# A change to a kernel

A Trainium2 kernel in Tile. Each change is traced through the code before it is run; then its result is given, and at the end why.

## The inputs

From the reference program:

~~~python
D_MODEL = 1024
BATCH = 1
SEQ = 512
DEPTH = 2
HEAD_DIM = 64
A_GROUPS = ((128, 1), (512, 4), (2048, 16))
A_HEADS_PER_GROUP = 4
A_HEADS = A_HEADS_PER_GROUP * len(A_GROUPS)
A_WIDTH = A_HEADS * HEAD_DIM
B_HEADS = D_MODEL // HEAD_DIM
B_WIDTH = B_HEADS * HEAD_DIM
N_A = DEPTH // 2
N_B = DEPTH - N_A
D_FF = 2816
CONV_W = 3
ROPE_DIM = HEAD_DIM // 4
ROPE_THETA = 500000.0
BLK = 128
EPS = 1e-6
NEG = -1e30
kernel_name = "yoco_dilated_fox_convffn_trunk"
_drawn_inputs = setup_inputs
def setup_inputs(seed: int = 0) -> dict:
    key = jax.random.key(seed)
    ks = jax.random.split(key, 14)
    def nrm(k, shape, fan_in):
        return jax.random.normal(k, shape, jnp.float32) * fan_in ** -0.5
    return {
        "x": jax.random.normal(ks[0], (BATCH, SEQ, D_MODEL), jnp.float32),
        "norm_gains": 1.0 + 0.05 * jax.random.normal(ks[1], (DEPTH, 4, D_MODEL), jnp.float32),
        "w_qkv_a": nrm(ks[2], (N_A, D_MODEL, 3 * A_WIDTH), D_MODEL),
        "w_o_a": nrm(ks[3], (N_A, A_WIDTH, D_MODEL), A_WIDTH),
        "w_q_b": nrm(ks[4], (N_B, D_MODEL, B_WIDTH), D_MODEL),
        "w_o_b": nrm(ks[5], (N_B, B_WIDTH, D_MODEL), B_WIDTH),
        "kv_norm": 1.0 + 0.05 * jax.random.normal(ks[6], (D_MODEL,), jnp.float32),
        "w_kvf": nrm(ks[7], (D_MODEL, 2 * B_WIDTH + B_HEADS), D_MODEL),
        "b_f": 3.0 + 0.5 * jax.random.normal(ks[8], (B_HEADS,), jnp.float32),
        "w_up": nrm(ks[9], (DEPTH, D_MODEL, 2 * D_FF), D_MODEL),
        "conv_w": nrm(ks[10], (DEPTH, CONV_W, 2 * D_FF), CONV_W),
        "conv_b": 0.01 * jax.random.normal(ks[11], (DEPTH, 2 * D_FF), jnp.float32),
        "w_down": nrm(ks[12], (DEPTH, D_FF, D_MODEL), D_FF),
    }
def setup_inputs(seed=0):
    import zlib
    import numpy as np
    out = dict(_drawn_inputs(seed))
    spreads = {}
    factors = {'conv_b': 4.734}
    for name, (base, spread) in spreads.items():
        noise = np.random.default_rng([zlib.crc32(name.encode()), seed]).standard_normal(out[name].shape)
        drawn = base * np.exp(spread * noise) if base else spread * noise
        out[name] = __import__('jax').numpy.asarray(drawn.astype(out[name].dtype))
    for name, factor in factors.items():
        out[name] = (out[name] * factor).astype(out[name].dtype)
    return out
~~~

## The kernel

This version passes the check below.

~~~python
from contextlib import ExitStack
import concourse.bass as bass
import concourse.tile as tile
from concourse import mybir
from concourse.masks import make_identity
from concourse._compat import with_exitstack
F32 = mybir.dt.float32
F32R = mybir.dt.float32r
BF16 = mybir.dt.bfloat16
AF = mybir.ActivationFunctionType
ALU = mybir.AluOpType
D = 1024
T = 512
NB = 4
KD = D // 128
HD = 64
DFF = 2816
NF = DFF // 128
EPS = 1e-6
NEG = -1e30
BIG = 3.0e38
class Weights:
    def __init__(self, nc, raw_pool, new_pair, pieces):
        self.nc, self.raw_pool, self.new_pair, self.pieces = nc, raw_pool, new_pair, pieces
        self.ahead, self.ahead_dma = 4, 2
        self.raw, self.ready = {}, {}
        self.n_dma = self.n_split = self.n_get = 0
    def load(self, n):
        while self.n_dma < min(n, len(self.pieces)):
            raw = self.raw_pool.tile([128, 1024], F32, tag="wraw", name="wraw")
            for dst, src in self.pieces[self.n_dma](raw):
                self.nc.sync.dma_start(dst, src)
            self.raw[self.n_dma] = raw
            self.n_dma += 1
    def split(self, n):
        while self.n_split < min(n, len(self.pieces)):
            self.load(self.n_split + 1 + self.ahead_dma)
            raw = self.raw.pop(self.n_split)
            pair = self.new_pair()
            self.nc.scalar.copy(pair[:, 0], raw)
            self.nc.vector.tensor_tensor(pair[:, 1], raw, pair[:, 0].bitcast(F32), ALU.subtract)
            self.ready[self.n_split] = (pair[:, 0], pair[:, 1])
            self.n_split += 1
    def get(self):
        self.n_get += 1
        self.split(self.n_get + self.ahead - 1)
        return self.ready.pop(self.n_get - 1)
@with_exitstack
def trunk_kernel(ctx, tc, x, norm_gains, w_qkv_a, w_o_a, w_q_b, w_o_b, kv_norm, w_kvf, b_f,
                 w_up, conv_w, conv_b, w_down, rope, out):
    nc = tc.nc
    act, dve, pool, pe, sp = nc.scalar, nc.vector, nc.gpsimd, nc.tensor, nc.sync
    cst = ctx.enter_context(tc.tile_pool(name="cst", bufs=1))
    p8 = ctx.enter_context(tc.tile_pool(name="p8", bufs=17))
    pw = ctx.enter_context(tc.tile_pool(name="pw", bufs=3))
    p4 = ctx.enter_context(tc.tile_pool(name="p4", bufs=6))
    p2 = ctx.enter_context(tc.tile_pool(name="p2", bufs=6))
    sml = ctx.enter_context(tc.tile_pool(name="sml", bufs=6))
    psp = ctx.enter_context(tc.tile_pool(name="psp", bufs=8, space=bass.MemoryType.PSUM))
    def t8(shape, dt=F32, name="t8"):
        return p8.tile(shape, dt, tag="t8", name=name)
    def t4(shape, dt=F32, name="t4"):
        return p4.tile(shape, dt, tag="t4", name=name)
    def t2(shape, dt=F32, name="t2"):
        return p2.tile(shape, dt, tag="t2", name=name)
    def bank(shape, name="bank"):
        return psp.tile(shape, F32, tag="ps", name=name)
    def small(n, name):
        return sml.tile([128, n], F32, tag=name, name=name)
    xv, outv = x[0], out[0]
    def cols(w, k0, nk, c0, nc_):
        return w[k0 * 128:(k0 + nk) * 128, c0:c0 + nc_].rearrange("(k p) c -> p k c", p=128)
    wqkv = w_qkv_a[0]
    pieces = []
    def add(f):
        pieces.append(f)
    for g in range(3):
        for s in range(4):
            def f(raw, g=g, s=s):
                v = raw.rearrange("p (k c) -> p k c", k=2)
                return [(v[:, :, 0:256], cols(wqkv, 2 * s, 2, g * 256, 256)),
                        (v[:, :, 256:512], cols(wqkv, 2 * s, 2, 768 + g * 256, 256))]
            add(f)
    for g in range(3):
        for s in range(2):
            add(lambda raw, g=g, s=s: [(raw.rearrange("p (k c) -> p k c", k=4),
                                        cols(wqkv, 4 * s, 4, 1536 + g * 256, 256))])
    def add_rows(w, n):
        for kc in range(n):
            add(lambda raw, kc=kc: [(raw, w[kc * 128:(kc + 1) * 128, :])])
    def add_cols(w, c):
        add(lambda raw, c=c: [(raw.rearrange("p (k c) -> p k c", k=8), cols(w, 0, 8, c, 128))])
    def add_ffn(l):
        for c in range(NF):
            add_cols(w_up[l], c * 128)
            add_cols(w_up[l], DFF + c * 128)
        add_rows(w_down[l], NF)
    add_rows(w_o_a[0], 6)
    add_ffn(0)
    for c in range(8):
        add_cols(w_kvf, c * 128)
    for hf in range(2):
        for s in range(4):
            add(lambda raw, hf=hf, s=s: [(raw.rearrange("p (k c) -> p k c", k=2),
                                          cols(w_kvf, 2 * s, 2, 1024 + hf * 512, 512))])
    for c in range(8):
        add_cols(w_q_b[0], c * 128)
    add_rows(w_o_b[0], 8)
    add_ffn(1)
    W = Weights(nc, pw, lambda: t8([128, 2, 1024], F32R, name="w"), pieces)
    ctx.enter_context(tc.manual_schedule())
    h = cst.tile([128, NB, D], F32, name="h")
    def load_x(b):
        sp.dma_start(h[:, b, :], xv[b * 128:(b + 1) * 128, :])
    def load_gain(src, name):
        t = t4([128, D], name=name)
        sp.dma_start(t, bass.AP(tensor=src.tensor, offset=src.offset, ap=[[0, 128], [1, D]]))
        return t
    load_x(0)
    W.load(1)
    gain_next = load_gain(norm_gains[0, 0], "gain00")
    W.load(2)
    load_x(1)
    W.load(3)
    rp = t4([128, 8, 32], name="rope")
    sp.dma_start(rp, rope)
    ident = cst.tile([128, 128], F32, name="ident")
    make_identity(nc, ident)
    eps_t = cst.tile([128, 1], F32, name="eps_t")
    dve.memset(eps_t, EPS)
    mask0 = cst.tile([128, 256], F32, name="mask0")
    mask2 = cst.tile([128, 128], F32, name="mask2")
    pool.memset(mask0, 0.0)
    pool.affine_select(mask0[:, 0:128], mask0[:, 0:128], pattern=[[1, 128]], compare_op=ALU.is_ge,
                       fill=NEG, base=0, channel_multiplier=-1)
    pool.affine_select(mask0[:, 128:256], mask0[:, 128:256], pattern=[[-1, 128]], compare_op=ALU.is_ge,
                       fill=NEG, base=0, channel_multiplier=1)
    same = cst.tile([128, 4], F32, name="same")
    dve.tensor_reduce(same, ident.rearrange("p (a c) -> p c a", c=4), axis=mybir.AxisListType.X, op=ALU.add)
    dve.tensor_scalar(same, same, -NEG, NEG, ALU.mult, ALU.add)
    dve.tensor_tensor(mask2.rearrange("p (a c) -> p a c", c=4),
                      mask0[:, 128:256].rearrange("p (a c) -> p a c", c=4),
                      same[:, None, :].to_broadcast([128, 32, 4]), ALU.add)
    sel = cst.tile([4, 4, HD], F32, name="sel")
    pool.memset(sel, 1.0)
    pool.affine_select(sel, sel, pattern=[[-1, 4], [0, HD]], compare_op=ALU.is_equal,
                       fill=0.0, base=0, channel_multiplier=1)
    def mm3(o, ah, al, bh, bl, first, last):
        pe.matmul(o, ah, bh, start=first, stop=False)
        pe.matmul(o, ah, bl, start=False, stop=False)
        pe.matmul(o, al, bh, start=False, stop=last)
    def rstd_of(src, eps_bias):
        sd = small(1, "sd")
        if eps_bias:
            act.activation(sd, src, AF.Sqrt, bias=eps_t)
        else:
            act.activation(sd, src, AF.Sqrt)
        r = small(1, "rs")
        dve.reciprocal(r, sd)
        return r
    def rstd_h(b):
        ss = small(1, "s1")
        junk = t2([128, D], BF16, name="junk")
        act.activation(junk, h[:, b, :], AF.Square, scale=1.0 / 32, accum_out=ss)
        return rstd_of(ss, True)
    H2 = (slice(0, 512), slice(512, 1024))
    def normed(b, r, gain):
        xn = t4([128, D], name="xn")
        for s in H2:
            dve.scalar_tensor_tensor(xn[:, s], h[:, b, s], r, gain[:, s], ALU.mult, ALU.mult)
        return xn
    class Mix:
        def __init__(self, gain):
            self.gain, self.st = gain, {}
        def half(self, b, hf, o):
            if hf == 0:
                self.st[b] = (small(2, "ss"), t4([128, D], name="mix"))
            ss, m = self.st[b]
            junk = t2([128, 512], BF16, name="junk")
            act.activation(junk, o, AF.Square, scale=1.0 / 32, accum_out=ss[:, hf:hf + 1])
            dve.tensor_tensor(m[:, H2[hf]], o, self.gain[:, H2[hf]], ALU.mult)
        def add(self, b):
            ss, m = self.st.pop(b)
            v = small(1, "vr")
            dve.tensor_scalar(v, ss[:, 0:1], ss[:, 1:2], EPS, ALU.add, ALU.add)
            r = rstd_of(v, False)
            dve.scalar_tensor_tensor(h[:, b, :], m, r, h[:, b, :], ALU.mult, ALU.add)
    def new_xT(name):
        hi = [t8([128, 4, T], F32R, name=f"{name}h{i}") for i in range(2)]
        lo = [t8([128, 4, T], F32R, name=f"{name}l{i}") for i in range(2)]
        return hi, lo
    def transpose_in(b, xn, xT):
        for i in range(2):
            pt = bank([128, 4, 128], name="xt_ps")
            for k in range(4):
                pe.transpose(pt[:, k, :], xn[:, (4 * i + k) * 128:(4 * i + k + 1) * 128], ident)
            s = slice(b * 128, b * 128 + 128)
            hi, lo = xT[0][i], xT[1][i]
            act.copy(hi[:, :, s], pt)
            dve.tensor_tensor(lo[:, :, s], pt, hi[:, :, s].bitcast(F32), ALU.subtract)
    def xs(xT, kc, s):
        return xT[0][kc // 4][:, kc % 4, s], xT[1][kc // 4][:, kc % 4, s]
    def feat_mm(w, xT, o, s):
        wh, wl = (t.rearrange("p (k c) -> p k c", k=8) for t in w)
        for kc in range(KD):
            bh, bl = xs(xT, kc, s)
            mm3(o[:, s], wh[:, kc, :], wl[:, kc, :], bh, bl, kc == 0, kc == KD - 1)
    ALL, LO, HI = slice(0, 512), slice(0, 256), slice(256, 512)
    def proj_out(KC, R, get_act, bd, ahead):
        banks = [[bank([128, 512], name="acc") for _ in range(2)] for _ in range(NB)]
        def step(kc, w, b, hf):
            ah, al = get_act(kc)
            s = slice(b * 128, b * 128 + 128)
            mm3(banks[b][hf], ah[:, s], al[:, s], w[0][:, H2[hf]], w[1][:, H2[hf]], kc == 0, kc == KC - 1)
        for kc in range(KC - R):
            w = W.get()
            for b in range(NB):
                for hf in range(2):
                    step(kc, w, b, hf)
        ws = []
        for b in range(NB):
            for hf in range(2):
                for i in range(R):
                    if b == 0 and hf == 0:
                        W.ahead = ahead + R - i
                        ws.append(W.get())
                    step(KC - R + i, ws[i], b, hf)
                bd.half(b, hf, banks[b][hf])
        W.ahead = 4
    class Boundary:
        def __init__(self, gain_mix, gain_next, name):
            self.mix, self.gain_next, self.name = Mix(gain_mix), gain_next, name
            self.xn, self.r = {}, {}
            self.xT = None
        def half(self, b, hf, o):
            self.mix.half(b, hf, o)
            if hf == 0:
                if b >= 2:
                    self.transpose(b - 2)
                if b >= 1:
                    self.norm(b - 1)
            else:
                self.mix.add(b)
        def norm(self, b):
            self.r[b] = rstd_h(b)
            self.xn[b] = normed(b, self.r[b], self.gain_next)
        def transpose(self, b):
            if self.xT is None:
                self.xT = new_xT(self.name)
            transpose_in(b, self.xn.pop(b), self.xT)
    class Final:
        def __init__(self, gain_mix):
            self.mix = Mix(gain_mix)
        def half(self, b, hf, o):
            self.mix.half(b, hf, o)
            if hf:
                self.mix.add(b)
                sp.dma_start(outv[b * 128:(b + 1) * 128, :], h[:, b, :])
    def first_products(bd, n):
        bd.norm(3)
        outs = [bank([128, T], name="first") for _ in range(n)]
        ws = []
        for i, o in enumerate(outs):
            ws.append(W.get())
            feat_mm(ws[i], bd.xT, o, LO)
            if i == 0:
                bd.transpose(2)
            if i == 2:
                bd.transpose(3)
        for w, o in zip(ws, outs):
            feat_mm(w, bd.xT, o, HI)
        return outs
    def load_conv(l):
        rows = t2([44, 4, 128], name="cv_rows")
        for j in range(3):
            sp.dma_start(rows[:, j, :], conv_w[l, j].rearrange("(c p) -> c p", p=128))
        sp.dma_start(rows[:, 3, :], conv_b[l].rearrange("(c p) -> c p", p=128))
        pc = bank([128, 4, 44], name="cv_ps")
        for j in range(4):
            pe.transpose(pc[:, j, :], rows[:, j, :], ident[:44, :44])
        cp = sml.tile([128, 4, 44], F32, tag="conv", name="conv", bufs=2)
        dve.tensor_copy(cp, pc)
        return cp
    def ffn(bd, cp, nxt, ahead):
        hT = [None] * 6
        hs = {}
        def prep(j):
            if j < NF // 2:
                hs[j] = t = t8([128, 2, 2, T], F32R, name="hs")
                src = hT[j // 2][:, 2 * (j % 2):2 * (j % 2) + 2, :]
                act.copy(t[:, 0], src)
                dve.tensor_tensor(t[:, 1], src, t[:, 0].bitcast(F32), ALU.subtract)
        def get_act(kc):
            if kc % 2 == 0 and kc // 2 + 1 not in hs:
                prep(kc // 2 + 1)
            return hs[kc // 2][:, 0, kc % 2], hs[kc // 2][:, 1, kc % 2]
        def post(c, banks):
            bb = t4([128, 2, T], name="bb")
            for s, ch in ((0, c), (1, NF + c)):
                ps = banks[s]
                act.activation(bb[:, s, :], ps, AF.Identity, bias=cp[:, 3, ch:ch + 1], scale=cp[:, 2, ch:ch + 1])
                dve.scalar_tensor_tensor(bb[:, s, 1:], ps[:, :T - 1], cp[:, 1, ch:ch + 1], bb[:, s, 1:],
                                         ALU.mult, ALU.add)
                dve.scalar_tensor_tensor(bb[:, s, 2:], ps[:, :T - 2], cp[:, 0, ch:ch + 1], bb[:, s, 2:],
                                         ALU.mult, ALU.add)
            act.activation(bb[:, 0, :], bb[:, 0, :], AF.Gelu_apprx_tanh)
            if c % 4 == 0:
                hT[c // 4] = t8([128, 4, T], name=f"hT{c // 4}")
            pool.tensor_tensor(hT[c // 4][:, c % 4, :], bb[:, 0, :], bb[:, 1, :], ALU.mult)
        first = first_products(bd, 4)
        post(0, first[0:2])
        post(1, first[2:4])
        for c in range(2, NF):
            if c == NF - 1:
                prep(0)
                prep(1)
            banks = []
            for s in range(2):
                o = bank([128, T], name="up")
                feat_mm(W.get(), bd.xT, o, ALL)
                banks.append(o)
            post(c, banks)
        proj_out(NF, 4, get_act, nxt, ahead)
    st = t4([128, 12, 36], name="stat")
    pool.memset(st, 0.0)
    xT = new_xT("xa")
    xn = {}
    def tok(t, g, b):
        if g == 0:
            return t[:, b * 128:(b + 1) * 128]
        return t.rearrange("p (l r) -> p r l", r=4)[:, b, :]
    def ax(g, b, kc):
        return tok(xT[0][kc // 4][:, kc % 4, :], g, b), tok(xT[1][kc // 4][:, kc % 4, :], g, b)
    qks, qkT, PT, V = {}, {}, {}, {}
    def qk_post(g, b, o):
        qk = t2([128, 8, HD], name="qk")
        act.copy(qk.rearrange("p a d -> p (a d)"), o)
        tu = t2([128, 2, 8, 16], name="tu")
        rb = 4 * min(g, 1) + b
        c2 = rp[:, rb, None, 0:16].to_broadcast([128, 8, 16])
        s_lo = rp[:, rb, None, 16:24].to_broadcast([128, 8, 8])
        s_hi = rp[:, rb, None, 24:32].to_broadcast([128, 8, 8])
        pool.tensor_tensor(tu[:, 0], qk[:, :, 0:16], c2, ALU.mult)
        pool.tensor_tensor(tu[:, 1, :, 0:8], qk[:, :, 8:16], s_lo, ALU.mult)
        pool.tensor_tensor(tu[:, 1, :, 8:16], qk[:, :, 0:8], s_hi, ALU.mult)
        pool.tensor_tensor(qk[:, :, 0:16], tu[:, 0], tu[:, 1], ALU.add)
        qks[g, b] = qk
    def qk_transpose(g, b):
        qk = qks.pop((g, b)).rearrange("p a d -> p (a d)")
        o = bank([128, 4, 128], name="qkT_ps")
        for i in range(4):
            pe.transpose(o[:, i, :], qk[:, i * 128:(i + 1) * 128], ident)
        if b == 0:
            qkT[g] = t8([128, 4, 4, 128], name=f"qkT{g}")
        dve.tensor_copy(qkT[g][:, b], o)
    P = {}
    def softmax(g, b, hd, s, mask, p):
        gb = 4 * g + b
        dve.tensor_tensor_reduce(p, s, mask, -0.125, BIG, ALU.add, ALU.min, st[:, gb, hd:hd + 1])
        act.activation(p, p, AF.Exp, bias=st[:, gb, hd:hd + 1], scale=-1.0,
                       accum_out=st[:, gb, 32 + hd:33 + hd])
    def scores(g, b):
        q = qkT[g]
        k0 = 0 if (g == 0 and b) else 1
        n = 256 if g == 0 else 128
        p = None
        for hh in range(2):
            hs_ = slice(64 * hh, 64 * hh + 64)
            o = bank([128, 2, n], name="s_ps")
            for pr in range(2):
                if g == 0:
                    ov = o[:, pr, k0 * 128:].rearrange("p (k c) -> p k c", c=128)
                    pe.matmul(ov, q[hs_, b, pr, :], q[hs_, b - 1 + k0:b + 1, 2 + pr, :], start=True, stop=True)
                else:
                    pe.matmul(o[:, pr, :], q[hs_, b, pr, :], q[hs_, b, 2 + pr, :], start=True, stop=True)
            if g == 0 or hh == 0:
                p = t2([128, 512 // n, n], name="p")
                P[g, b, hh] = p
            for pr in range(2):
                if g == 0:
                    softmax(g, b, 2 * pr + hh, o[:, pr, k0 * 128:], mask0[:, k0 * 128:], p[:, pr, k0 * 128:])
                else:
                    softmax(g, b, 2 * pr + hh, o[:, pr, :], mask0[:, 128:256] if g == 1 else mask2,
                            p[:, 2 * hh + pr, :])
    def p_transpose(g, b):
        if b == 0:
            PT[g] = [t8([128, 4, 4, 128], name=f"PT{g}_{i}") for i in range(2 if g == 0 else 1)]
        for pr in range(len(PT[g])):
            p = P.pop((g, b, pr))
            o = bank([128, 4, 128], name="pT_ps")
            js = [0, 1, 2, 3] if (g or b) else [1, 3]
            pf = p.rearrange("p a c -> p (a c)")
            for j in js:
                pe.transpose(o[:, j, :], pf[:, j * 128:(j + 1) * 128], ident)
            if len(js) == 4:
                act.copy(PT[g][pr][:, b], o)
            else:
                for j in js:
                    act.copy(PT[g][pr][:, b, j], o[:, j, :])
    oraw = {}
    def pv(g, pr):
        o = bank([128, T], name="o_ps")
        for b in range(4):
            for hh in range(2):
                hd = 2 * pr + hh
                ov = o[64 * hh:64 * hh + 64, b * 128:(b + 1) * 128]
                vs = slice(hd * 64, hd * 64 + 64)
                if g == 0:
                    ks = [0, 1] if b else [1]
                    for k in ks:
                        pe.matmul(ov, V[g][:, b - 1 + k, vs], PT[g][hh][:, b, 2 * pr + k, :],
                                  start=k == ks[0], stop=k == 1)
                else:
                    pe.matmul(ov, V[g][:, b, vs], PT[g][0][:, b, 2 * hh + pr, :], start=True, stop=True)
        t = t2([128, T], name="oraw")
        nat = (lambda a: a) if g == 0 else (lambda a: a.rearrange("p (l r) -> p r l", r=4))
        src = o if g == 0 else o.rearrange("p (r l) -> p r l", r=4)
        act.copy(nat(t), src)
        oraw[g, pr] = t
    fac = {}
    def stat_transpose(g):
        o = bank([36, 4, 128], name="st_ps")
        for b in range(4):
            pe.transpose(o[:, b, :], st[:, 4 * g + b, :], ident)
        if g == 0:
            fac["m"] = t8([4, 3, T], name="st_m")
            fac["l"] = t8([4, 3, T], name="st_l")
        for key, p0 in (("m", 0), ("l", 32)):
            d, s = fac[key][:, g, :], o[p0:p0 + 4].rearrange("p b c -> p (b c)")
            if g:
                d = d.rearrange("p (l r) -> p r l", r=4)
                s = s.rearrange("p (r l) -> p r l", r=4)
            act.copy(d, s)
    def factors():
        m, l = fac["m"], fac["l"]
        mn = t2([4, T], name="mn")
        dve.tensor_tensor(mn, m[:, 0, :], m[:, 1, :], ALU.min)
        dve.tensor_tensor(mn, mn, m[:, 2, :], ALU.min)
        dve.tensor_tensor(m, mn[:, None, :].to_broadcast([4, 3, T]), m, ALU.subtract)
        act.activation(m, m, AF.Exp)
        dve.tensor_tensor(l, l, m, ALU.mult)
        dve.tensor_tensor(mn, l[:, 0, :], l[:, 1, :], ALU.add)
        dve.tensor_tensor(mn, mn, l[:, 2, :], ALU.add)
        dve.reciprocal(mn, mn)
        dve.tensor_tensor(m, m, mn[:, None, :].to_broadcast([4, 3, T]), ALU.mult)
    OT = {}
    def combine(g, pr):
        fb = bank([128, T], name="f_ps")
        pe.matmul(fb, sel[:, 2 * pr:2 * pr + 2, :], fac["m"][:, g, :], start=True, stop=True)
        o = oraw.pop((g, pr))
        dve.tensor_tensor(o, o, fb, ALU.mult)
        if pr == 0:
            OT[g] = t8([128, 2, 2, T], F32R, name=f"OT{g}")
        act.copy(OT[g][:, 0, pr, :], o)
        dve.tensor_tensor(OT[g][:, 1, pr, :], o, OT[g][:, 0, pr, :].bitcast(F32), ALU.subtract)
    def v_proj(g, between):
        banks = []
        ws = [[t.rearrange("p (k c) -> p k c", k=4) for t in W.get()] for _ in range(2)]
        for b in range(4):
            if b % 2 == 0:
                banks.append(bank([128, 2, 256], name="v_ps"))
            for kc in range(KD):
                wh, wl = ws[kc // 4]
                ah, al = ax(g, b, kc)
                mm3(banks[b // 2][:, b % 2, :], ah, al, wh[:, kc % 4, :], wl[:, kc % 4, :],
                    kc == 0, kc == KD - 1)
            if b % 2:
                for f in between[b // 2]:
                    f()
        V[g] = t4([128, 4, 256], name=f"V{g}")
        for i in range(2):
            act.copy(V[g][:, 2 * i:2 * i + 2, :], banks[i])
    def later(f, *a):
        return lambda: f(*a)
    L = later
    xn[0] = normed(0, rstd_h(0), gain_next)
    transpose_in(0, xn[0], xT)
    W.split(2)
    xn[1] = normed(1, rstd_h(1), gain_next)
    load_x(2)
    W.split(3)
    load_x(3)
    W.split(4)
    ws = []
    for b in range(NB):
        o = bank([128, T], name="qk_ps")
        for kc in range(KD):
            if kc == 5 and b + 1 < NB:
                transpose_in(b + 1, xn[b + 1], xT)
                if b + 2 < NB:
                    xn[b + 2] = normed(b + 2, rstd_h(b + 2), gain_next)
            if b == 0 and kc % 2 == 0:
                ws.append([t.rearrange("p (k c) -> p k c", k=2) for t in W.get()])
            wh, wl = ws[kc // 2]
            ah, al = ax(0, b, kc)
            mm3(o, ah, al, wh[:, kc % 2, :], wl[:, kc % 2, :], kc == 0, kc == KD - 1)
        qk_post(0, b, o)
    def qk_proj(g, between):
        banks = [bank([128, T], name="qk_ps") for _ in range(4)]
        for s in range(4):
            w = W.get()
            wh, wl = (t.rearrange("p (k c) -> p k c", k=2) for t in w)
            for b in range(4):
                for k in range(2):
                    kc = 2 * s + k
                    ah, al = ax(g, b, kc)
                    mm3(banks[b], ah, al, wh[:, k, :], wl[:, k, :], kc == 0, kc == KD - 1)
            for f in between[s]:
                f()
        for b in range(4):
            qk_post(g, b, banks[b])
    qk_proj(1, [[L(qk_transpose, 0, 0), L(qk_transpose, 0, 1)],
                [L(qk_transpose, 0, 2), L(scores, 0, 0)],
                [L(qk_transpose, 0, 3), L(scores, 0, 1)],
                [L(scores, 0, 2), L(p_transpose, 0, 0)]])
    qk_proj(2, [[L(qk_transpose, 1, 0), L(qk_transpose, 1, 1), L(scores, 0, 3), L(p_transpose, 0, 1)],
                [L(qk_transpose, 1, 2), L(scores, 1, 0), L(p_transpose, 0, 2)],
                [L(qk_transpose, 1, 3), L(scores, 1, 1), L(p_transpose, 0, 3)],
                [L(scores, 1, 2), L(p_transpose, 1, 0)]])
    v_proj(0, [[L(qk_transpose, 2, 0), L(qk_transpose, 2, 1), L(scores, 1, 3), L(p_transpose, 1, 1)],
               [L(qk_transpose, 2, 2), L(qk_transpose, 2, 3), L(scores, 2, 0), L(scores, 2, 1),
                L(p_transpose, 1, 2), L(p_transpose, 1, 3)]])
    v_proj(1, [[L(scores, 2, 2), L(scores, 2, 3), L(pv, 0, 0), L(p_transpose, 2, 0)],
               [L(pv, 0, 1), L(p_transpose, 2, 1), L(p_transpose, 2, 2), L(p_transpose, 2, 3),
                L(stat_transpose, 0), L(stat_transpose, 1), L(stat_transpose, 2), factors]])
    v_proj(2, [[L(pv, 1, 0), L(pv, 1, 1)],
               [L(combine, 0, 0), L(combine, 0, 1), L(combine, 1, 0), L(combine, 1, 1)]])
    for pr in range(2):
        pv(2, pr)
    for pr in range(2):
        combine(2, pr)
    cp = load_conv(0)
    bd = Boundary(load_gain(norm_gains[0, 1], "gain01"), load_gain(norm_gains[0, 2], "gain02"), "xb")
    proj_out(6, 4, lambda kc: (OT[kc // 2][:, 0, kc % 2, :], OT[kc // 2][:, 1, kc % 2, :]), bd, 4)
    bd2 = Boundary(load_gain(norm_gains[0, 3], "gain03"), load_gain(kv_norm, "gainkv"), "xk")
    ffn(bd, cp, bd2, 4)
    gq = load_gain(norm_gains[1, 0], "gain10")
    kT = [t8([128, 4, T], name=f"kT{i}") for i in range(2)]
    first = first_products(bd2, 4)
    for c in range(8):
        if c < 4:
            o = first[c]
        else:
            o = bank([128, T], name="k_ps")
            feat_mm(W.get(), bd2.xT, o, ALL)
        (act.copy if c % 2 else dve.tensor_copy)(kT[c // 4][:, c % 4, :], o)
    wf = t2([128, 3, 8, 16], name="wf")
    sp.dma_start(wf[:, 0], w_kvf[:, 2048:2064].rearrange("(k p) c -> p k c", p=128))
    wfh = sml.tile([128, 8, 16], F32R, tag="wfh", name="wfh", bufs=1)
    wfl = sml.tile([128, 8, 16], F32R, tag="wfl", name="wfl", bufs=1)
    dve.tensor_copy(wfh, wf[:, 0])
    dve.tensor_tensor(wfl, wf[:, 0], wfh.bitcast(F32), ALU.subtract)
    bfc = sml.tile([16, 1], F32, tag="bfc", name="bfc", bufs=1)
    sp.dma_start(bfc, b_f.rearrange("(p o) -> p o", o=1))
    fo = bank([16, T], name="f_ps")
    for kc in range(KD):
        bh, bl = xs(bd2.xT, kc, ALL)
        mm3(fo, wfh[:, kc, :], wfl[:, kc, :], bh, bl, kc == 0, kc == KD - 1)
    z = t2([16, T], name="z")
    act.activation(z, fo, AF.Identity, bias=bfc)
    u = t2([16, T], name="u")
    e = t2([16, T], name="e")
    dve.tensor_scalar(u, z, -1.0, None, ALU.mult)
    dve.tensor_tensor(u, u, z, ALU.min)
    act.activation(e, u, AF.Exp)
    dve.tensor_scalar(u, e, 1.0, None, ALU.add)
    dve.scalar_tensor_tensor(e, u, -1.0, e, ALU.add, ALU.subtract)
    dve.tensor_scalar(z, z, 0.0, None, ALU.min)
    lg = t2([16, T], name="lg")
    act.activation(lg, u, AF.Ln)
    dve.reciprocal(u, u)
    dve.tensor_tensor(e, e, u, ALU.mult)
    dve.tensor_tensor(lg, lg, e, ALU.subtract)
    dve.tensor_tensor(z, z, lg, ALU.subtract)
    dve.memset(u, 1.0)
    c8 = t2([16, T], name="c8")
    dve.tensor_tensor_scan(c8, u, z, 0.0, ALU.mult, ALU.add)
    dve.tensor_scalar(c8, c8, 8.0, None, ALU.mult)
    cd = tc.dram_tile([16, T], F32, name="cd")
    sp.dma_start(cd, c8)
    Vt = [t8([128, 4, 512], name=f"Vt{i}") for i in range(2)]
    for hf in range(2):
        banks = [bank([128, 512], name="v_ps") for _ in range(4)]
        for s in range(4):
            w = W.get()
            wh, wl = (t.rearrange("p (k c) -> p k c", k=2) for t in w)
            for b in range(4):
                for k in range(2):
                    kc = 2 * s + k
                    ah, al = xs(bd2.xT, kc, slice(b * 128, b * 128 + 128))
                    mm3(banks[b], ah, al, wh[:, k, :], wl[:, k, :], kc == 0, kc == KD - 1)
            if hf == 1:
                transpose_in(s, xnq.pop(s), xTq)
                if s + 1 < NB:
                    xnq[s + 1] = normed(s + 1, bd2.r[s + 1], gq)
        for b in range(4):
            (act.copy if b % 2 else dve.tensor_copy)(Vt[hf][:, b, :], banks[b])
        if hf == 0:
            cqp = bank([128, 4, 16], name="cq_ps")
            for b in range(4):
                pe.transpose(cqp[:, b, :], c8[:, b * 128:(b + 1) * 128], ident[:16, :16])
            cq = sml.tile([128, 4, 16], F32, tag="cq", name="cq", bufs=1)
            dve.tensor_copy(cq, cqp)
            xTq = new_xT("xq")
            xnq = {0: normed(0, bd2.r[0], gq)}
    cks = {}
    def load_ck(j):
        t = t4([128, 2, T], name="ck")
        s = cd[2 * j:2 * j + 2, :]
        sp.dma_start(t, bass.AP(tensor=s.tensor, offset=s.offset, ap=[[0, 128], [T, 2], [1, T]]))
        cks[j] = t
    qT = {}
    qps = {}
    def q_part(j, i):
        if i == 0:
            qps[j] = (bank([128, T], name="q_ps"), [t.rearrange("p (k c) -> p k c", k=8) for t in W.get()])
        o, (wh, wl) = qps[j]
        for kc in (2 * i, 2 * i + 1):
            bh, bl = xs(xTq, kc, ALL)
            mm3(o, wh[:, kc, :], wl[:, kc, :], bh, bl, kc == 0, kc == KD - 1)
        if i == 3:
            qT[j] = t2([128, T], name="qT")
            act.copy(qT[j], o)
            del qps[j]
    prob = {}
    bia = {}
    def f_bias(j, i):
        n = (i + 1) * 128
        bias = t4([128, 2, T], name="bias")
        for hh in range(2):
            hd = 2 * j + hh
            pool.tensor_scalar(bias[:, hh, :n], cks[j][:, hh, :n], -1.0, cq[:, i, hd:hd + 1], ALU.mult, ALU.add)
        pool.affine_select(bias[:, :, n - 128:n], bias[:, :, n - 128:n], pattern=[[0, 2], [-1, 128]],
                           compare_op=ALU.is_ge, fill=NEG, base=0, channel_multiplier=1)
        bia[j, i] = bias
    def f_scores(j, i):
        n = (i + 1) * 128
        s = [bank([128, T], name="s_ps") for _ in range(2)]
        for hh in range(2):
            hs_ = slice(64 * hh, 64 * hh + 64)
            pe.matmul(s[hh][:, :n], qT[j][hs_, i * 128:(i + 1) * 128], kT[j // 4][hs_, j % 4, :n],
                      start=True, stop=True)
        return s
    def f_exp(j, i, s):
        n = (i + 1) * 128
        bias = bia.pop((j, i))
        p = t4([128, 2, T], name="prob")
        nm, ls = small(2, "nm"), small(2, "ls")
        for hh in range(2):
            dve.tensor_tensor_reduce(p[:, hh, :n], s[hh][:, :n], bias[:, hh, :n], -0.125, BIG, ALU.add, ALU.min,
                                     nm[:, hh:hh + 1])
            act.activation(p[:, hh, :n], p[:, hh, :n], AF.Exp, bias=nm[:, hh:hh + 1], scale=-1.0,
                           accum_out=ls[:, hh:hh + 1])
        prob[j, i] = (p, ls)
    def f_norm(j, i):
        n = (i + 1) * 128
        p, ls = prob[j, i]
        rl = small(2, "rl")
        dve.reciprocal(rl, ls)
        for hh in range(2):
            dve.tensor_scalar(p[:, hh, :n], p[:, hh, :n], rl[:, hh:hh + 1], None, ALU.mult)
    pT = {}
    def f_transpose(j, i):
        p, _ = prob.pop((j, i))
        for hh in range(2):
            o = bank([128, 4, 128], name="pT_ps")
            for k in range(i + 1):
                pe.transpose(o[:, k, :], p[:, hh, k * 128:(k + 1) * 128], ident)
            t = t2([128, 4, 128], name="pT")
            (act.copy if hh else dve.tensor_copy)(t[:, :i + 1], o[:, :i + 1])
            pT[j, i, hh] = t
    ops = {}
    OTb = {}
    def f_pv(j, i):
        if i == 0:
            ops[j] = bank([128, T], name="o_ps")
        o = ops[j]
        for k in range(i + 1):
            for hh in range(2):
                hd = 2 * j + hh
                pe.matmul(o[64 * hh:64 * hh + 64, i * 128:(i + 1) * 128],
                          Vt[hd // 8][:, k, (hd % 8) * 64:(hd % 8) * 64 + 64], pT[j, i, hh][:, k, :],
                          start=k == 0, stop=k == i)
        del pT[j, i, 0], pT[j, i, 1]
        if i == 3:
            if j % 2 == 0:
                OTb[j // 2] = t8([128, 2, 2, T], F32R, name=f"OTb{j // 2}")
            t = OTb[j // 2]
            act.copy(t[:, 0, j % 2, :], o)
            dve.tensor_tensor(t[:, 1, j % 2, :], o, t[:, 0, j % 2, :].bitcast(F32), ALU.subtract)
            del ops[j]
    units = [(j, i) for j in range(8) for i in range(4)]
    load_ck(0)
    for i in range(4):
        q_part(0, i)
    f_bias(0, 0)
    for n in range(len(units) + 2):
        if n < len(units):
            j, i = units[n]
            if i == 0 and j + 1 < 8:
                load_ck(j + 1)
            s = f_scores(j, i)
        if n >= 2:
            f_pv(*units[n - 2])
        if 1 <= n <= len(units):
            f_norm(*units[n - 1])
        if n < len(units):
            f_exp(j, i, s)
            if n + 1 < len(units):
                f_bias(*units[n + 1])
            if j + 1 < 8:
                q_part(j + 1, i)
        if 1 <= n <= len(units):
            f_transpose(*units[n - 1])
    cp = load_conv(1)
    bd = Boundary(load_gain(norm_gains[1, 1], "gain11"), load_gain(norm_gains[1, 2], "gain12"), "xc")
    proj_out(8, 4, lambda kc: (OTb[kc // 2][:, 0, kc % 2, :], OTb[kc // 2][:, 1, kc % 2, :]), bd, 4)
    ffn(bd, cp, Final(load_gain(norm_gains[1, 3], "gain13")), 0)
_INS = ["x", "norm_gains", "w_qkv_a", "w_o_a", "w_q_b", "w_o_b", "kv_norm", "w_kvf", "b_f",
        "w_up", "conv_w", "conv_b", "w_down"]
_OUTS = [((1, 512, 1024), "float32")]
def _rope_table():
    import numpy as np
    inv = np.float32(500000.0) ** (-np.arange(0, 16, 2, dtype=np.float32) / np.float32(16))
    ang = np.arange(T, dtype=np.float32)[:, None] * inv.astype(np.float32)[None, :]
    c, s = np.cos(ang), np.sin(ang)
    t = np.concatenate([c, c, -s, s], axis=1).astype(np.float32)
    n = np.arange(T)
    g1 = n.reshape(128, 4).T.reshape(-1)
    return np.ascontiguousarray(t[np.concatenate([n, g1])].reshape(8, 128, 32).transpose(1, 0, 2))
def kernel(**inputs):
    import numpy as _np
    import concourse.bacc as _bacc
    import concourse.tile as _tile
    from concourse import mybir as _mybir
    from concourse.bass_utils import run_bass_kernel_spmd as _run
    nc = _bacc.Bacc("TRN2", target_bir_lowering=False, num_devices=1)
    arrays, args = {}, []
    vals = [(name, _np.ascontiguousarray(inputs[name])) for name in _INS] + [("rope", _rope_table())]
    for name, a in vals:
        arrays[f"in_{name}_dram"] = a
        args.append(nc.dram_tensor(f"in_{name}_dram", a.shape, _mybir.dt.from_np(a.dtype), kind="ExternalInput").ap())
    for i, (shape, dtype) in enumerate(_OUTS):
        dt = _mybir.dt.from_np(_np.dtype(dtype))
        args.append(nc.dram_tensor(f"out_{i}_dram", shape, dt, kind="ExternalOutput").ap())
    with _tile.TileContext(nc) as tc:
        trunk_kernel(tc, *args)
    r = _run(nc, [arrays], core_ids=[0])
    return r.results[0]["out_0_dram"]
~~~

## The check

Each version is built for the chip and then run in the instruction-level simulator with its race detector on. The run must end, and the outputs must be finite and agree with the reference within bounds. A version can fail by a data race, a semaphore race, a deadlock, NaN or inf, wrong values, a read of memory that it has not written, or a refusal by the build. The simulator fills memory that was never written with NaN and refuses most reads of bytes that still belong to an earlier tile. Tile gives a tile its slot at its first write; tiles of one tag take their slots in the order in which the code first writes them, while other ready work may be reordered; a deadlock over slots is found when the kernel is built. The race detector takes semaphore waits and drains, with what follows from them, as order. Queue order serves between TensorE's matmuls and transposes, except in the row-tile case below; on another engine it does not order a compute instruction's write after an earlier compute instruction's read, whatever the distance. It also counts as data races, when nothing orders them, two engines on one PSUM bank and 32-partition quadrant, reads included; two matmuls from different row tiles of one tiling mode into one bank and quadrant; and two Pool instructions in which different Q7 cores both read or both write the same 16 partitions, the cores being counted from each operand's start partition. A wait on an engine's compute instruction covers its earlier compute instructions. Most reads of SBUF or PSUM bytes last written under another tensor's name are refused, padding included.

## Change 1, to the kernel above

~~~diff
--- before.py
+++ after.py
@@ -20,14 +20,14 @@
 NEG = -1e30
 BIG = 3.0e38
 class Weights:
-    def __init__(self, nc, raw_pool, new_pair, pieces):
-        self.nc, self.raw_pool, self.new_pair, self.pieces = nc, raw_pool, new_pair, pieces
+    def __init__(self, nc, new_raw, new_pair, pieces):
+        self.nc, self.new_raw, self.new_pair, self.pieces = nc, new_raw, new_pair, pieces
         self.ahead, self.ahead_dma = 4, 2
         self.raw, self.ready = {}, {}
         self.n_dma = self.n_split = self.n_get = 0
     def load(self, n):
         while self.n_dma < min(n, len(self.pieces)):
-            raw = self.raw_pool.tile([128, 1024], F32, tag="wraw", name="wraw")
+            raw = self.new_raw(self.n_dma)
             for dst, src in self.pieces[self.n_dma](raw):
                 self.nc.sync.dma_start(dst, src)
             self.raw[self.n_dma] = raw
@@ -107,7 +107,14 @@
         add_cols(w_q_b[0], c * 128)
     add_rows(w_o_b[0], 8)
     add_ffn(1)
-    W = Weights(nc, pw, lambda: t8([128, 2, 1024], F32R, name="w"), pieces)
+    early = []
+    def new_raw(n):
+        if n >= 6:
+            return pw.tile([128, 1024], F32, tag="wraw", name="wraw")
+        if n % 2 == 0:
+            early.append(t8([128, 2, 1024], name="wearly"))
+        return early[-1][:, n % 2]
+    W = Weights(nc, new_raw, lambda: t8([128, 2, 1024], F32R, name="w"), pieces)
     ctx.enter_context(tc.manual_schedule())
     h = cst.tile([128, NB, D], F32, name="h")
     def load_x(b):
@@ -116,18 +123,23 @@
         t = t4([128, D], name=name)
         sp.dma_start(t, bass.AP(tensor=src.tensor, offset=src.offset, ap=[[0, 128], [1, D]]))
         return t
+    eps_t = cst.tile([128, 1], F32, name="eps_t")
+    dve.memset(eps_t, EPS)
     load_x(0)
+    gain_next = load_gain(norm_gains[0, 0], "gain00")
     W.load(1)
-    gain_next = load_gain(norm_gains[0, 0], "gain00")
-    W.load(2)
     load_x(1)
-    W.load(3)
+    W.load(4)
+    load_x(2)
     rp = t4([128, 8, 32], name="rope")
     sp.dma_start(rp, rope)
+    load_x(3)
+    act.activation(sml.tile([128, 1], F32, tag="sd", name="warm"), eps_t, AF.Sqrt)
     ident = cst.tile([128, 128], F32, name="ident")
     make_identity(nc, ident)
-    eps_t = cst.tile([128, 1], F32, name="eps_t")
-    dve.memset(eps_t, EPS)
+    warm = bank([128, 512], name="warm")
+    for i in range(24):
+        pe.transpose(warm[:, 0:128], ident, ident)
     mask0 = cst.tile([128, 256], F32, name="mask0")
     mask2 = cst.tile([128, 128], F32, name="mask2")
     pool.memset(mask0, 0.0)
@@ -206,17 +218,28 @@
             bh, bl = xs(xT, kc, s)
             mm3(o[:, s], wh[:, kc, :], wl[:, kc, :], bh, bl, kc == 0, kc == KD - 1)
     ALL, LO, HI = slice(0, 512), slice(0, 256), slice(256, 512)
-    def proj_out(KC, R, get_act, bd, ahead):
-        banks = [[bank([128, 512], name="acc") for _ in range(2)] for _ in range(NB)]
+    def proj_out(KC, R, get_act, bd, ahead, hook=None):
+        banks = {}
         def step(kc, w, b, hf):
             ah, al = get_act(kc)
             s = slice(b * 128, b * 128 + 128)
-            mm3(banks[b][hf], ah[:, s], al[:, s], w[0][:, H2[hf]], w[1][:, H2[hf]], kc == 0, kc == KC - 1)
-        for kc in range(KC - R):
-            w = W.get()
+            if kc == 0:
+                banks[b, hf] = bank([128, 512], name="acc")
+            mm3(banks[b, hf], ah[:, s], al[:, s], w[0][:, H2[hf]], w[1][:, H2[hf]], kc == 0, kc == KC - 1)
+        if hook is None:
+            for kc in range(KC - R):
+                w = W.get()
+                for b in range(NB):
+                    for hf in range(2):
+                        step(kc, w, b, hf)
+        else:
+            ws = [W.get() for _ in range(KC - R)]
             for b in range(NB):
-                for hf in range(2):
-                    step(kc, w, b, hf)
+                if b == NB - 1:
+                    hook()
+                for kc in range(KC - R):
+                    for hf in range(2):
+                        step(kc, ws[kc], b, hf)
         ws = []
         for b in range(NB):
             for hf in range(2):
@@ -225,7 +248,7 @@
                         W.ahead = ahead + R - i
                         ws.append(W.get())
                     step(KC - R + i, ws[i], b, hf)
-                bd.half(b, hf, banks[b][hf])
+                bd.half(b, hf, banks[b, hf])
         W.ahead = 4
     class Boundary:
         def __init__(self, gain_mix, gain_next, name):
@@ -333,7 +356,9 @@
         return tok(xT[0][kc // 4][:, kc % 4, :], g, b), tok(xT[1][kc // 4][:, kc % 4, :], g, b)
     qks, qkT, PT, V = {}, {}, {}, {}
     def qk_post(g, b, o):
-        qk = t2([128, 8, HD], name="qk")
+        if b == 0:
+            qks[g] = t8([128, 4, 8, HD], name=f"qk{g}")
+        qk = qks[g][:, b]
         act.copy(qk.rearrange("p a d -> p (a d)"), o)
         tu = t2([128, 2, 8, 16], name="tu")
         rb = 4 * min(g, 1) + b
@@ -344,9 +369,8 @@
         pool.tensor_tensor(tu[:, 1, :, 0:8], qk[:, :, 8:16], s_lo, ALU.mult)
         pool.tensor_tensor(tu[:, 1, :, 8:16], qk[:, :, 0:8], s_hi, ALU.mult)
         pool.tensor_tensor(qk[:, :, 0:16], tu[:, 0], tu[:, 1], ALU.add)
-        qks[g, b] = qk
     def qk_transpose(g, b):
-        qk = qks.pop((g, b)).rearrange("p a d -> p (a d)")
+        qk = qks[g][:, b].rearrange("p a d -> p (a d)")
         o = bank([128, 4, 128], name="qkT_ps")
         for i in range(4):
             pe.transpose(o[:, i, :], qk[:, i * 128:(i + 1) * 128], ident)
@@ -473,14 +497,12 @@
     def later(f, *a):
         return lambda: f(*a)
     L = later
+    W.ahead = 1
     xn[0] = normed(0, rstd_h(0), gain_next)
+    W.split(1)
     transpose_in(0, xn[0], xT)
+    xn[1] = normed(1, rstd_h(1), gain_next)
     W.split(2)
-    xn[1] = normed(1, rstd_h(1), gain_next)
-    load_x(2)
-    W.split(3)
-    load_x(3)
-    W.split(4)
     ws = []
     for b in range(NB):
         o = bank([128, T], name="qk_ps")
@@ -491,6 +513,7 @@
                     xn[b + 2] = normed(b + 2, rstd_h(b + 2), gain_next)
             if b == 0 and kc % 2 == 0:
                 ws.append([t.rearrange("p (k c) -> p k c", k=2) for t in W.get()])
+                W.ahead = 4 if kc == 6 else 2
             wh, wl = ws[kc // 2]
             ah, al = ax(0, b, kc)
             mm3(o, ah, al, wh[:, kc % 2, :], wl[:, kc % 2, :], kc == 0, kc == KD - 1)
@@ -505,10 +528,10 @@
                     kc = 2 * s + k
                     ah, al = ax(g, b, kc)
                     mm3(banks[b], ah, al, wh[:, k, :], wl[:, k, :], kc == 0, kc == KD - 1)
+                if s == 3:
+                    qk_post(g, b, banks[b])
             for f in between[s]:
                 f()
-        for b in range(4):
-            qk_post(g, b, banks[b])
     qk_proj(1, [[L(qk_transpose, 0, 0), L(qk_transpose, 0, 1)],
                 [L(qk_transpose, 0, 2), L(scores, 0, 0)],
                 [L(qk_transpose, 0, 3), L(scores, 0, 1)],
@@ -517,21 +540,23 @@
                 [L(qk_transpose, 1, 2), L(scores, 1, 0), L(p_transpose, 0, 2)],
                 [L(qk_transpose, 1, 3), L(scores, 1, 1), L(p_transpose, 0, 3)],
                 [L(scores, 1, 2), L(p_transpose, 1, 0)]])
-    v_proj(0, [[L(qk_transpose, 2, 0), L(qk_transpose, 2, 1), L(scores, 1, 3), L(p_transpose, 1, 1)],
+    v_proj(0, [[L(scores, 1, 3), L(qk_transpose, 2, 0), L(qk_transpose, 2, 1), L(p_transpose, 1, 1)],
                [L(qk_transpose, 2, 2), L(qk_transpose, 2, 3), L(scores, 2, 0), L(scores, 2, 1),
                 L(p_transpose, 1, 2), L(p_transpose, 1, 3)]])
     v_proj(1, [[L(scores, 2, 2), L(scores, 2, 3), L(pv, 0, 0), L(p_transpose, 2, 0)],
-               [L(pv, 0, 1), L(p_transpose, 2, 1), L(p_transpose, 2, 2), L(p_transpose, 2, 3),
-                L(stat_transpose, 0), L(stat_transpose, 1), L(stat_transpose, 2), factors]])
-    v_proj(2, [[L(pv, 1, 0), L(pv, 1, 1)],
-               [L(combine, 0, 0), L(combine, 0, 1), L(combine, 1, 0), L(combine, 1, 1)]])
-    for pr in range(2):
-        pv(2, pr)
-    for pr in range(2):
-        combine(2, pr)
+               [L(stat_transpose, 0), L(stat_transpose, 1), L(stat_transpose, 2), factors,
+                L(p_transpose, 2, 1), L(p_transpose, 2, 2), L(p_transpose, 2, 3), L(pv, 0, 1)]])
+    v_proj(2, [[L(pv, 1, 0), L(pv, 1, 1)], [L(combine, 0, 0), L(combine, 0, 1)]])
+    pv(2, 0)
+    combine(1, 0)
+    pv(2, 1)
+    combine(1, 1)
+    def late():
+        combine(2, 0)
+        combine(2, 1)
     cp = load_conv(0)
     bd = Boundary(load_gain(norm_gains[0, 1], "gain01"), load_gain(norm_gains[0, 2], "gain02"), "xb")
-    proj_out(6, 4, lambda kc: (OT[kc // 2][:, 0, kc % 2, :], OT[kc // 2][:, 1, kc % 2, :]), bd, 4)
+    proj_out(6, 4, lambda kc: (OT[kc // 2][:, 0, kc % 2, :], OT[kc // 2][:, 1, kc % 2, :]), bd, 4, late)
     bd2 = Boundary(load_gain(norm_gains[0, 3], "gain03"), load_gain(kv_norm, "gainkv"), "xk")
     ffn(bd, cp, bd2, 4)
     gq = load_gain(norm_gains[1, 0], "gain10")
~~~

### Trace

1. The hunks in order.
- `Weights`: `raw_pool` becomes `new_raw(n)`. Pieces 0..5 go in pairs into three F32 tiles of tag t8, the rest into tag wraw.
- Start: `eps_t` moves up and the x loads come earlier. A Sqrt write goes to a tile of tag sd, and 24 transposes go to a bank "warm".
- `proj_out`: banks are made at kc == 0, and a `hook` form has its own loop.
- `qk_post` / `qk_transpose`: qk moves from four t2 tiles to one t8 tile per group.
- Prologue: `W.ahead` runs 1, 2, 4, with fewer early splits.
- `qk_proj`: `qk_post` moves inside the b loop at s == 3.
- Lists: `scores(1,3)`, the stats, `factors`, `pv(0,1)`, `pv(2,*)` and `combine` are reordered. `combine(2,*)` goes into the hook.

2. Raw views. `early[-1][:, n % 2]` of [128,2,1024] is [128,1024]. Pieces 0..5 are all of the first kind, with `rearrange("p (k c) -> p k c", k=2)` giving [128,2,512], and the two DMAs fill 0:256 and 256:512. All 1024 columns are written before `scalar.copy(pair[:, 0], raw)`. n=0,2,4 append and n=1,3,5 reuse the last tile. Loads run in order, so `early[-1]` is always the right pair. The F32R operand is still the pair, written by the copy and the subtract.

3. Weight counters.
- `load(1)` and `load(4)` fetch pieces 0..3. `split(1)` and `split(2)` make w0 and w1; their inner loads (3 and 4) add nothing.
- b=0, kc=0: n_get=1, split(1) does nothing, pop 0.
- kc=2: ahead 2, split(3), load(5), pop 1.
- kc=4: split(4), load(6), pop 2.
- kc=6: split(5), load(7), piece 6 goes into wraw, pop 3, then ahead 4.
- The next get is n_get=5 with split(8). Splitting index k loads through index k+2, so wraw holds at most k, k+1 and k+2: three tiles for three slots.

Every pop finds its entry.

4. Can t8 exceed 17 in program order? By the end of b=0 there are at most three early tiles, four xa, w0..w4 and qk0: 13. Even with w5..w7 and nothing released it is 16. By then early0 and early1 have had their last read, and w0..w3 are released after b=3.
- `qk_proj(1)`, s=3: xa 4, qkT0, PT0 2, qk1, weights 5 = 13, since qk0 ended at s=2.
- `qk_proj(2)` end: xa 4, PT0 2, qkT1, PT1, qk2, weights 5 = 14.
- `v_proj(0)` adds qkT2: 15.
- `v_proj(1)`: xa 4, PT0 2, PT1, PT2, st_m, st_l, weights 3 = 13. qkT2 ended with `scores(2,3)`, ahead of PT2's first write.

The larger qk tile fits.

5. Late t8. In `v_proj(2)`: xa 4, PT1, PT2, factors 2, OT0, weights 5 = 14. In the hook: weights 5, OT0, OT1, the two factor tiles, OT2 = 10. The R phase has ahead=8 and n_get=3 counted inside this projection, so eight pairs, indices 2..9. With three OT and four xb that is 15. The first two pairs had their last use in the b=3 loop just before. No t8 allocation waits for a later accessor.

6. t2 has six slots. `scores(0,0)` and `(0,1)` hold four, and a `tu` in the moved `qk_post` makes five and then goes. `scores(0,2)` makes exactly six, then `p_transpose(0,0)` frees two. `scores(0,3)` makes six again, and `p_transpose(0,1)` frees two. In `v_proj(1)`, four P plus oraw(0,0) is five. After `p_transpose(2,0)` it is four, and `mn` makes five. After `pv(1,1)` four oraw are live. The combines of group 0 leave two, `pv(2,0)` makes three, and each following pair returns to two. `rows` in `load_conv` makes three while both group-2 oraw await the hook. Boundary junk comes after the hook. No seventh is needed.

7. PSUM. The hook form makes banks for b=0,1,2: six. The hook's two `f_ps` each end with a VectorE multiply, so the peak is seven, or eight if both overlap. b=3 then takes two: eight in all, after both f_ps reads. The cv_ps bank is read by `tensor_copy(cp, pc)` before the projection. `qk_proj` holds four banks with two for scores in between, as before, and the earlier `qk_post` only shortens their lives.

8. Accumulation. In the hook loop each (b, hf) gets kc=0 with start, kc=1, then kc 2..5 in the R phase, with stop at 5. Each has its own bank, so a start does not clear another's has_written bits; the Trainium skill's PSUM page says the clear covers the bank and the quadrants written. In the plain form kc=0 visits all eight pairs first, so the dictionary is complete.

9. Does the projection read an OT too soon? kc 0 and 1 read OT[0], finished by `combine(0,1)` in `v_proj(2)`. kc 2 and 3 read OT[1], finished by `combine(1,1)` before `proj_out`. kc 4 and 5 read OT[2], first touched in the R phase after the hook at b == 3. `OT[kc // 2]` is looked up at call time, so the key exists.

10. Moved statistics. `stat_transpose(2)` needs every group-2 softmax. `scores(2,3)` is in between[0], ahead of it. `factors` needs all three groups in st_m and st_l, which are copied just before. `pv(0,1)` needs only V0 and PT0, and both stay live. `pv(2,0)` follows V[2]. `scores(1,3)` ahead of `qk_transpose(2,0)` uses qkT1, finished at s=2 of `qk_proj(2)`.

11. qk slices. `qks[g][:, b]` is [128,8,64]. ACT writes all of it before Pool rotates 0:16 and TensorE transposes it. b=0 creates the tile in each group. Pool operands all start at partition 0, so each Q7 core keeps its own partitions.

12. Warm-up. `eps_t` is memset before the Sqrt. The sd tile is [128,1] in a tag of the same size and is never read. `warm` takes 24 fp32 transposes of `ident`, after `make_identity`. All are K=128 on the same PE tile, so queue order covers the overwrites. Its slot passes to later TensorE writes, which start at K=128 too (xt_ps, qk_ps). Nobody reads the bank, so no stale value enters.

13. t4: gain00, rope, stat and the xn tiles keep their order, and V0..V2 keep theirs. The early x loads write disjoint slices of `h`, so `normed` reads landed blocks under `h`'s own dependencies.

14. Forecast: no fault met. The riskiest new access is the late OT2 with eight accumulation banks. It is closed by `if b == NB - 1: hook()`, when only six banks are live, and by OT2's first read in the R phase. What remains is a slot miscount; the tightest is t2 at exactly six.

Verdict before the run: it passes the check (chance of passing: 88 in 100).

### Result

The version passed the check.

## Why change 1 passed

A near version deadlocked:

~~~text
DeadlockException: Deadlock detected!
Tile wraw_1618 (needed by I-1619, InstDMACopy from kernel.py::32) is waiting for a slot of tag 'wraw' (without tag= or offset=, a tile's tag is its name) of pool 'pw' (bufs=3); all of that tag's slots are held by wraw_1353, wraw_1549, wraw_1589.
Tile f_ps_1578 (needed by I-1579, InstMatmult from kernel.py::464) is waiting for a slot of tag 'ps' of pool 'psp' (bufs=8); all of that tag's slots are held by acc_1541, acc_1542, acc_1543, acc_1544, acc_1545, acc_1546, acc_1547, acc_1548.
If the tiles on a line above must be live at the same time, raise bufs= for their tag or give some of them another tag.
[cut]
~~~

From that version to this one:

~~~diff
--- before.py
+++ after.py
@@ -220,16 +220,25 @@
     ALL, LO, HI = slice(0, 512), slice(0, 256), slice(256, 512)
     def proj_out(KC, R, get_act, bd, ahead, hook=None):
-        banks = [[bank([128, 512], name="acc") for _ in range(2)] for _ in range(NB)]
+        banks = {}
         def step(kc, w, b, hf):
             ah, al = get_act(kc)
             s = slice(b * 128, b * 128 + 128)
-            mm3(banks[b][hf], ah[:, s], al[:, s], w[0][:, H2[hf]], w[1][:, H2[hf]], kc == 0, kc == KC - 1)
-        for kc in range(KC - R):
-            w = W.get()
+            if kc == 0:
+                banks[b, hf] = bank([128, 512], name="acc")
+            mm3(banks[b, hf], ah[:, s], al[:, s], w[0][:, H2[hf]], w[1][:, H2[hf]], kc == 0, kc == KC - 1)
+        if hook is None:
+            for kc in range(KC - R):
+                w = W.get()
+                for b in range(NB):
+                    for hf in range(2):
+                        step(kc, w, b, hf)
+        else:
+            ws = [W.get() for _ in range(KC - R)]
             for b in range(NB):
-                for hf in range(2):
-                    step(kc, w, b, hf)
-            if hook:
-                hook(kc)
+                if b == NB - 1:
+                    hook()
+                for kc in range(KC - R):
+                    for hf in range(2):
+                        step(kc, ws[kc], b, hf)
         ws = []
         for b in range(NB):
@@ -240,5 +249,5 @@
                         ws.append(W.get())
                     step(KC - R + i, ws[i], b, hf)
-                bd.half(b, hf, banks[b][hf])
+                bd.half(b, hf, banks[b, hf])
         W.ahead = 4
     class Boundary:
@@ -543,8 +552,7 @@
     pv(2, 1)
     combine(1, 1)
-    def late(kc):
-        if kc == 0:
-            combine(2, 0)
-            combine(2, 1)
+    def late():
+        combine(2, 0)
+        combine(2, 1)
     cp = load_conv(0)
     bd = Boundary(load_gain(norm_gains[0, 1], "gain01"), load_gain(norm_gains[0, 2], "gain02"), "xb")
~~~

The easiest place to break is the `ps` tag in `proj_out`, where eight `acc` banks stay open until `bd.half` reads them in the last phase, and `combine(2, 0)` needs a bank for `f_ps`.

In the near version `hook(kc)` ran after the whole kc = 0 pass. That pass had made the first write to all eight banks. The message shows it: `f_ps_1578` waits while `acc_1541` to `acc_1548` hold all eight slots. Those banks end only after kc = 5, whose activations come from OT[2], and `combine` writes OT[2] after reading `f_ps`. So nothing could free a slot. The `wraw` line is likely a follow-on; the message does not connect the two.

Here `step` makes a bank only at kc == 0, and the hook form runs b outermost with `if b == NB - 1: hook()`. Six banks are open at the hook, so two slots serve the two `f_ps` tiles. The last two `acc` banks follow once VectorE has read those. Before the hook only kc 0 and 1 run, reading OT[0], so OT[2] is not needed early.

The rule comes from the message and the check: a slot is taken at first write, in code order, and held to the last access.

On a chip. No chip run of this version is shown, and a pass in the simulator leaves that open.

The trace in hindsight. The forecast was right. Step 7 decided it, with step 9: six banks at the hook, and OT[2] first read afterwards.
False counts, all too high. Step 4: in `qk_proj` a get leaves four weight pairs, and PT0 and PT1 are first written after the last read of the current one, so "weights 5 = 13" is 11 and "weights 5 = 14" is 12; "adds qkT2: 15" is 14, since qkT1 ended with `scores(1,3)`. Step 5: "OT0, weights 5 = 14" should be a peak of 12 (xa 4, PT1, PT2, st_m, weights 5), as st_l ended in `factors` and OT0 is first written only after the last reads of PT1 and xa; "OT1, the two factor tiles, OT2 = 10" is 9, again without st_l; "three OT and four xb that is 15" is 14, since OT0 had its last read in the b = 3 loop before the R phase. None reaches 17, so the conclusion stands.
The pass settles the doubt over "t2 at exactly six", which recounts as six.

To carry over. When work that needs a PSUM bank is moved into a projection whose accumulators stay open, count the banks already first-written at that point, and check whether closing them depends on the moved work.
